# A change to a kernel

A Trainium2 kernel in raw Bass. Each change is traced through the code before it is run; then its result is given, and at the end why.

## The inputs

From the reference program:

~~~python
D_MODEL = 1024
BATCH = 1
SEQ = 1024
DEPTH = 1
DEC_BATCH = 8
DEC_SEQ = 1
PAST_LEN = 4096
PAGE_SIZE = 128
MLA_HEADS = 8
Q_LORA = 384
KV_LORA = 256
QK_NOPE = 64
QK_ROPE = 32
V_HEAD = 64
Q_BLOCK = 128
RET_HEADS = 4
RET_DK = 128
RET_DV = 256
RET_CHUNK = 128
PEER_HEADS = 8
N_KEYS = 128
N_EXPERTS = N_KEYS * N_KEYS
PEER_DQ = 256
PEER_TOPK = 16
PEER_BLOCK = 128
ROPE_BASE = 10000.0
EPS = 1e-6
IN_WIDTH = Q_LORA + KV_LORA + QK_ROPE + 2 * RET_HEADS * RET_DK + 2 * RET_HEADS * RET_DV + 2 * D_MODEL
kernel_name = 'hybrid_mla_retention_peer_step'
_drawn_inputs = setup_inputs
def setup_inputs(seed: int = 0) -> dict:
    key = jax.random.key(seed)
    ks = jax.random.split(key, 24)
    f32 = jnp.float32
    n_pages = PAST_LEN // PAGE_SIZE
    n_phys = (DEC_BATCH * n_pages * 5) // 4
    def nrm(k, shape, scale):
        return jax.random.normal(k, shape, f32) * scale
    def gain(k, shape):
        return 1.0 + 0.02 * jax.random.normal(k, shape, f32)
    page_table = jax.random.permutation(ks[5], n_phys)[: DEC_BATCH * n_pages].reshape(DEC_BATCH, n_pages).astype(jnp.int32)
    return {
        'x_prompt': nrm(ks[0], (BATCH, SEQ, D_MODEL), 1.0),
        'x_sample': nrm(ks[1], (DEC_BATCH, DEC_SEQ, D_MODEL), 1.0),
        'cache_ckv': nrm(ks[2], (DEPTH, n_phys, PAGE_SIZE, KV_LORA), 1.0),
        'cache_krope': nrm(ks[3], (DEPTH, n_phys, PAGE_SIZE, QK_ROPE), 1.0),
        'state_ret': nrm(ks[4], (DEPTH, DEC_BATCH, RET_HEADS, RET_DK, RET_DV), RET_DK ** -0.5),
        'page_table': page_table,
        'attn_norm_g': gain(ks[6], (DEPTH, D_MODEL)),
        'w_in': nrm(ks[7], (DEPTH, D_MODEL, IN_WIDTH), D_MODEL ** -0.5),
        'q_norm_g': gain(ks[8], (DEPTH, Q_LORA)),
        'w_uq': nrm(ks[9], (DEPTH, Q_LORA, MLA_HEADS * (QK_NOPE + QK_ROPE)), Q_LORA ** -0.5),
        'kv_norm_g': gain(ks[10], (DEPTH, KV_LORA)),
        'w_uk': nrm(ks[11], (DEPTH, KV_LORA, MLA_HEADS, QK_NOPE), KV_LORA ** -0.5),
        'w_uv': nrm(ks[12], (DEPTH, KV_LORA, MLA_HEADS, V_HEAD), KV_LORA ** -0.5),
        'ret_norm_g': gain(ks[13], (DEPTH, RET_HEADS * RET_DV)),
        'w_oa': nrm(ks[14], (DEPTH, MLA_HEADS * V_HEAD, D_MODEL), (MLA_HEADS * V_HEAD) ** -0.5),
        'w_ob': nrm(ks[15], (DEPTH, RET_HEADS * RET_DV, D_MODEL), (RET_HEADS * RET_DV) ** -0.5),
        'w_out': nrm(ks[16], (DEPTH, D_MODEL, D_MODEL), D_MODEL ** -0.5),
        'ffn_norm_g': gain(ks[17], (DEPTH, D_MODEL)),
        'peer_w_q': nrm(ks[18], (DEPTH, D_MODEL, PEER_HEADS * PEER_DQ), D_MODEL ** -0.5),
        'peer_sub_keys': nrm(ks[19], (DEPTH, 2, PEER_HEADS, N_KEYS, PEER_DQ // 2), (PEER_DQ // 2) ** -0.5),
        'peer_u': nrm(ks[20], (DEPTH, N_EXPERTS, D_MODEL), D_MODEL ** -0.5),
        'peer_v': nrm(ks[21], (DEPTH, N_EXPERTS, D_MODEL), PEER_HEADS ** -0.5),
        'final_norm_g': gain(ks[22], (D_MODEL,)),
    }
def setup_inputs(seed=0):
    import zlib
    import numpy as np
    out = dict(_drawn_inputs(seed))
    spreads = {}
    factors = {'cache_krope': 2.79,
     'q_norm_g': 8.0,
     'kv_norm_g': 2.738,
     'ret_norm_g': 10.425,
     'final_norm_g': 7.679,
     'ffn_norm_g': 4.343}
    for name, (base, spread) in spreads.items():
        noise = np.random.default_rng([zlib.crc32(name.encode()), seed]).standard_normal(out[name].shape)
        drawn = base * np.exp(spread * noise) if base else spread * noise
        out[name] = __import__('jax').numpy.asarray(drawn.astype(out[name].dtype))
    for name, factor in factors.items():
        out[name] = (out[name] * factor).astype(out[name].dtype)
    return out
~~~

## The kernel

This version passes the check below. Parts that the changes do not touch are left out, as marked.

~~~python
from contextlib import ExitStack
import numpy as np
import concourse.bass as bass
from concourse import mybir
ALU = mybir.AluOpType
ACT = mybir.ActivationFunctionType
F32 = mybir.dt.float32
I32 = mybir.dt.int32
U32 = mybir.dt.uint32
AX = mybir.AxisListType.X
ds = bass.ds
P = 128
EPS = 1e-6
ROPE_BASE = 10000.0
TOPK = 16
NEG = -1e30
# ... lines 17 to 19 left out
class Signal:
    def __init__(self, sem, per):
        self.sem, self.per = sem, per
    def wait(self, eng, t, k=None):
        value = t * self.per + (self.per if k is None else k)
        if isinstance(value, int) and value <= 0:
            return
        eng.wait_ge(self.sem, value)
class Link:
    def __init__(self, sem):
        self.sem, self.k = sem, 0
    def __call__(self, eng, ins):
        ins.then_inc(self.sem, 1)
        self.k += 1
        eng.wait_ge(self.sem, self.k)
# ... lines 35 to 37 left out
    def join(self, eng):
        eng.wait_ge(self.sem, self.k)
class Jobs:
    def __init__(self, filled, drained, order, banks, blocks, before=None):
# ... lines 42 to 51 stand in the diff
        return self.banks[self.at[t, name][i] % len(self.banks)]
    def may_fill(self, pe, t, name, i=0):
        j = self.at[t, name][i]
        if self.before is not None and j < len(self.banks):
            pe.wait_ge(self.before.drained, self.before.total)
        if j >= len(self.banks):
            pe.wait_ge(self.drained, j + 1 - len(self.banks))
    def wait_filled(self, eng, t, name, i=0):
        assert name not in self.blocks
        eng.wait_ge(self.filled, self.fills[t, name][i] + 1)
    def wait_drained(self, eng, t, name, i=0):
        if t >= 0:
            eng.wait_ge(self.drained, self.at[t, name][i] + 1)
def program(nc, a, out, const):
    _, SEQ, D = a["x_prompt"].shape
    NB = a["x_sample"].shape[0]
    _, NPHYS, PAGE, KVL = a["cache_ckv"].shape
    ROPE = a["cache_krope"].shape[3]
    _, _, RH, RDK, RDV = a["state_ret"].shape
    NPAGES = a["page_table"].shape[1]
# ... lines 72 to 74 left out
    VH = a["w_uv"].shape[3]
    _, _, PH, NK, PD = a["peer_sub_keys"].shape
    assert PAGE == P and NK == P and PD == P and RDK == P and D == 1024 and NB == 8
    HD = NOPE + ROPE
    T = SEQ // P
    KC = D // P
    QC = QL // P
    SCALE = float(HD) ** -0.5
    O_CKV, O_KR = QL, QL + KVL
    O_RQ = O_KR + ROPE
# ... lines 85 to 91 stand in the diff
    NA = len(stream)
    stream += [("uq", w_uq, c, min(BW, NH * HD - c)) for c in range(0, NH * HD, BW)]
    NU = len(stream) - NA
    for name, w, at, width in (("rg", w_in, O_RG, D), ("ob", w_ob, 0, D), ("oa", w_oa, 0, D), ("gate", w_in, O_GA, 2 * D),
                               ("out", w_out, 0, D), ("wq", w_q, 0, 2 * PH * PD)):
        stream += [(name, w, at + c, BW) for c in range(0, width, BW)]
    count = {}
    for name, _, _, _ in stream:
# ... lines 100 to 125 stand in the diff
        order += [(t, name) for name in ("uq", "rg", "ob", "oa", "gate", "out", "wq")]
# ... lines 127 to 134 stand in the diff
    def used_through(t, name, i):
        return sum(load_at[t, name, i])
    with ExitStack() as ctx:
        def sb(name, words, dt=F32):
            return ctx.enter_context(nc.sbuf_tensor(name, [P, words], dt))
        def sem(name):
            return ctx.enter_context(nc.semaphore(name))
        def signal(name, per=1):
            return Signal(sem(name), per)
# ... lines 144 to 150 stand in the diff
        q_gain_t = sb("q_gain_t", QC)
        ret_gain_t = sb("ret_gain_t", KC)
# ... lines 153 to 163 left out
        KV = sb("KV", max(NH * SEQ, NPAGES * KVL) + max(T * NH * VH, NPAGES * ROPE + 3072))
        VAT = max(NH * SEQ, NPAGES * KVL)
# ... lines 166 to 185 stand in the diff
        xr = [sb("xr0", D), sb("xr1", D)]
        diags = sb("diags", D)
# ... lines 188 to 192 left out
        xt = sb("xt", D)
        z = sb("z", O_RG)
        WK = sb("WK", max(4 * D, NPAGES * P) + 8)
        sc = [WK[:, 0:D], WK[:, 3 * D:4 * D]]
# ... lines 197 to 202 stand in the diff
        rqt, rqd, rkt, kd = (WK[:, i * 512:(i + 1) * 512] for i in range(4))
        at = WK[:, 3 * D:3 * D + 512]
        wide = sb("wide", 2 * D)
        t2, oret = wide[:, 0:D], wide[:, D:2 * D]
# ... lines 207 to 213 stand in the diff
        nr = sb("nr", 48)
        mx, nmx, sums = sb("mx", NH), sb("nmx", NH), sb("sums", NH)
# ... lines 216 to 261 left out
        bank = [PS[:, i * 512:(i + 1) * 512] for i in range(8)]
        const_in = sem("const_in")
        setup_in = sem("setup_in")
# ... lines 265 to 272 stand in the diff
        w_in_s = [sem(f"w_arrived{i}") for i in range(WSLOTS)]
        w_used = sem("w_used")
        def prob_groups(t):
            return -(-(t + 1) // 4)
        assert NU == 2
# ... lines 278 to 315 stand in the diff
        DS = Jobs(sem("s_dve_filled"), sem("s_dve_drained"), [(0, "out", 2), (0, "pscore", 1)], [PS[:, 4 * 512:6 * 512]],
                  blocks, DJ)
        x_normed = signal("x_normed")
# ... lines 319 to 327 left out
        pv_done = signal("pv_done")
# ... lines 329 to 334 left out
        merged = signal("merged")
        x2_normed = signal("x2_normed")
# ... lines 337 to 340 left out
        weighted = signal("weighted")
        committed = signal("committed")
# ... lines 343 to 348 stand in the diff
        v_dve_used = signal("v_dve_used")
        NPAIR = PH * TOPK
# ... lines 351 to 426 left out
        p_built = sem("p_built")
# ... lines 428 to 440 left out
        p_coefs = sem("p_coefs")
        p_summed = sem("p_summed")
# ... lines 443 to 450 stand in the diff
                    if n >= WSLOTS:
                        sp.wait_ge(w_used, n + 1 - WSLOTS)
                    at = (n % WSLOTS) * KPS * BW
# ... lines 454 to 459 stand in the diff
        def sp_residual(sp, t):
            sp.wait_ge(y_stored, 16 * max(t - 1, 0))
            if t == T:
                sp.dma_start(xr[t % 2][0:NB, :], a["x_sample"].rearrange("b s d -> (b s) d")).then_inc(xr_in.sem, 16)
            else:
                sp.dma_start(xr[t % 2][:, :], a["x_prompt"][0][ds(t * P, P), :]).then_inc(xr_in.sem, 16)
        def sp_front(sp, t, sample=False):
# ... lines 467 to 471 left out
            if sample:
                sp.dma_start(out["ckv_s"].rearrange("l b s c -> (l b s) c"), z[0:NB, O_CKV:O_KR]).then_inc(ckv_stored, 16)
                sp.dma_start(out["krope_s"].rearrange("l b s c -> (l b s) c"), knat[0:NB, NOPE:HD]).then_inc(ckv_stored, 16)
                sp_sample(sp)
            else:
                sp.dma_start(out["ckv_p"][0, 0].rearrange("n p c -> (n p) c")[ds(t * P, P), :],
                             z[:, O_CKV:O_KR]).then_inc(ckv_stored, 16)
                sp.dma_start(out["krope_p"][0, 0].rearrange("n p c -> (n p) c")[ds(t * P, P), :],
                             knat[:, NOPE:HD]).then_inc(ckv_stored, 16)
# ... lines 481 to 492 left out
        def sp_store_y(sp, t, n=P):
            y_ready.wait(sp, t)
            dst = (out["y_p"][0][ds(t * P, P), :] if n == P else out["y_s"].rearrange("b s d -> (b s) d"))
# ... lines 496 to 561 left out
            sp.dma_start(xload, a["x_prompt"][0][0:P, :]).then_inc(x_in.sem, 16)
# ... lines 563 to 590 left out
        def _(pool):
# ... lines 592 to 629 left out
        def transposes(J, t, pe, name, i, chunks, n=P, m=P):
            J.may_fill(pe, t, name, i)
            b = J.bank(t, name, i)
# ... lines 633 to 656 stand in the diff
                pe.wait_ge(w_in_s[n % WSLOTS], 16 * (n // WSLOTS + 1))
                if t == T:
                    w4 = wd // 4
                    for j in range(kn):
                        for q in range(4):
                            last = nc.tensor.matmul(bnk[32 * q:32 * (q + 1), 0:w4], lhs[:, (k0 + j) * P:(k0 + j) * P + 32],
                                                    wbuf[:, at + j * wd + q * w4:at + j * wd + (q + 1) * w4],
                                                    start=(k0 + j == 0), stop=(n == n0 + slots - 1 and j == kn - 1))
# ... lines 665 to 698 stand in the diff
            ret_gated.wait(pe, t)
            for i in range(2):
                transposes(J, tj, pe, "bT", i, [oret[:, (4 * i + k) * P:(4 * i + k + 1) * P] for k in range(4)])
            J.wait_drained(pe, tj, "bT", 1)
            for i in range(2):
                yield from pe_block(pe, J, t, "ob", i, t2)
        def pe_front(pe, t, sample=False):
            J, DD = (AS, DS) if sample else (A, DJ)
# ... lines 707 to 711 left out
            if not sample:
                J.wait_drained(pe, tj, "ckT")
# ... lines 714 to 867 left out
                last = nc.tensor.transpose(AS.bank(0, "qnT")[0:NOPE, h * NB:(h + 1) * NB], qb[0:NB, h * HD:h * HD + NOPE],
                                           ident[0:NB, 0:NB])
# ... lines 870 to 872 left out
                nc.tensor.transpose(AS.bank(0, "qrT")[0:ROPE, h * NB:(h + 1) * NB], qb[0:NB, h * HD + NOPE:(h + 1) * HD],
                                    ident[0:NB, 0:NB])
            krope_ready.wait(pe, T)
            nc.tensor.transpose(AS.bank(0, "qrT")[0:ROPE, NH * NB:(NH + 1) * NB], knat[0:NB, NOPE:HD],
                                ident[0:NB, 0:NB]).then_inc(AS.filled, 1)
# ... lines 878 to 948 left out
            def values(b):
                s_weight.wait(pe, b)
                s_pt.wait(pe, b)
                for c in range(NCH):
                    for j in range(4):
                        last = nc.tensor.matmul(bank[6][32 * j:32 * (j + 1), 0:KVL], WK[:, D + c * P + 32 * j:D + c * P + 32 * (j + 1)],
                                                page_at(b * NCH + c)[:, j * KVL:(j + 1) * KVL], start=(c == 0),
                                                stop=(c == NCH - 1 and j > 0))
                    last.then_inc(s_pv.sem, 1)
                if b == 0:
                    pe.wait_ge(s_flat, 16)
                nc.tensor.matmul(bank[6][0:32, 0:KVL], pnew4[:, 0:32], flat[:, b * KVL:(b + 1) * KVL], start=False,
                                 stop=True).then_inc(s_pv_new.sem, 1)
# ... lines 962 to 986 left out
        def pe_experts(pe):
            for step in range(STEPS):
                n = step - LAG
                if n >= 0 and on_pe[n]:
                    first = n - n % NPAIR
# ... lines 992 to 1003 left out
        def _(pe):
# ... lines 1005 to 1011 left out
            pe.wait_ge(KJ.drained, 4)
# ... lines 1013 to 1018 left out
            AS.wait_drained(pe, 0, "wq", 3)
            AS.wait_drained(pe, 0, "pqT", 3)
            DS.wait_drained(pe, 0, "pscore")
            pe.wait_ge(p_built, 3)
            nc.tensor.transpose(bank[0][:, 0:NB], p_owner, ident[0:NB, 0:NB]).then_inc(p_spread, 1)
# ... lines 1024 to 1027 left out
            for h in range(PH):
                pe.wait_ge(p_v_in[h], 16)
                for c in range(2):
# ... lines 1031 to 1074 stand in the diff
            for q in range(4):
                last = nc.scalar.activation(dst[0:NB, at_ + q * w4:at_ + (q + 1) * w4], b[32 * q:32 * q + NB, 0:w4], func, scale=scale)
            return last
        def act_gained(act, J, tj, name, i, dst, gain, count=4):
            J.wait_filled(act, tj, name, i)
            b = J.bank(tj, name, i)
            for k in range(count):
                g = count * i + k
                last = nc.scalar.activation(dst[:, g * P:(g + 1) * P], b[:, k * P:(k + 1) * P], ACT.Copy,
                                            scale=gain[:, g:g + 1])
            last.then_inc(J.drained, 1)
        def act_x_load(act, t):
            A.wait_drained(act, t - 1, "wq", 3)
# ... lines 1088 to 1135 stand in the diff
            for i in range(2):
                yield from act_block(act, J, t, tj, "ob", i,
                                     lambda b: act_into(oret, i * BW, b, BW, t))
        def act_front(act, t, sample=False):
# ... lines 1140 to 1144 left out
            act_drain(act, J, tj, "ckT", 0, lambda b: nc.scalar.activation(t2[:, 3 * P:5 * P], b[:, 0:2 * P], ACT.Copy))
            yield "lat"
            if not sample:
                act_drain(act, J, tj, "knat", 0, lambda b: nc.scalar.activation(
                    knat[:, :].rearrange("p (h d) -> p h d", h=NH)[:, :, 0:NOPE], b.rearrange("p (h d) -> p h d", h=NH), ACT.Copy))
                act_drain(act, J, tj, "value", 0, lambda b: nc.scalar.activation(
                    KV[:, ds(t * (NH * VH) + VAT, NH * VH)], b, ACT.Copy))
            for i in range(NU):
                if i == 1:
                    act_drain(act, J, tj, "rqT", 0, lambda b: nc.scalar.activation(rqt, b, ACT.Copy))
                    if not sample:
                        act_drain(act, J, tj, "rkT", 0, lambda b: nc.scalar.activation(rkt, b, ACT.Copy, scale=float(RDK) ** -0.5))
                wd = stream[NA + i][3]
# ... lines 1158 to 1166 left out
            def normed():
                ret_rstd.wait(act, t)
                for h in range(RH):
                    nc.scalar.activation(oret[:, h * RDV:(h + 1) * RDV], oret[:, h * RDV:(h + 1) * RDV], ACT.Identity,
                                         bias=rstat[:, RH + h:RH + h + 1],
                                         scale=rstat[:, 3 * RH + h:3 * RH + h + 1]).then_inc(ret_normed.sem, 1)
# ... lines 1173 to 1181 left out
            else:
                yield "reto"
                for i in range(2):
                    J.wait_filled(act, tj, "reto", i)
                    for h in (2 * i, 2 * i + 1):
                        last = nc.scalar.activation(oret[:, h * RDV:(h + 1) * RDV],
                                                    J.bank(tj, "reto", i)[:, (h % 2) * RDV:(h % 2 + 1) * RDV], ACT.Copy,
                                                    accum_out=rstat[:, h:h + 1])
# ... lines 1190 to 1204 left out
                for h in range(NH):
                    max_ready.wait(act, t, h + 1)
                    w = (t + 1) * P
                    nc.scalar.activation(sc[h % 2][:, 0:w], sc[h % 2][:, 0:w], ACT.Exp, bias=nmx[:, h:h + 1], scale=SCALE,
                                         accum_out=sums[:, h:h + 1]).then_inc(probs_ready.sem, 1)
# ... lines 1210 to 1215 left out
            if sample:
                yield from act_branch(act, J, t, tj)
            act_drain(act, J, tj, "ovT", 0, lambda b: nc.scalar.activation(t2[:, 0:512], b, ACT.Copy))
            for i in range(2):
                yield from act_block(act, J, t, tj, "oa", i,
# ... lines 1221 to 1228 stand in the diff
            for i in range(2):
                yield "out"
                if sample:
                    act.wait_ge(w_used, used_through(t, "out", i))
                    act_into(WK, i * BW, DS.bank(0, "out", i), BW, t).then_inc(s_out, 1)
                yield "out"
            for i in range(2):
                act_drain(act, J, tj, "x2T", i, lambda b: nc.scalar.activation(xt[:, 4 * i * P:4 * (i + 1) * P], b, ACT.Copy))
            yield "x2"
            DD = DS if sample else DJ
            def turned(i):
                if sample:
                    J.wait_filled(act, 0, "pqT", i)
                    act.wait_ge(p_built, 1)
                    for k in range(4):
                        h, c = 2 * i + k // 2, k % 2
                        at_ = 32 * (c * PH + h) + NB * (h % 4)
                        last = nc.scalar.activation(p_pad[:, at_:at_ + NB], J.bank(0, "pqT", i)[:, k * P:k * P + NB], ACT.Copy)
                    last.then_inc(J.drained, 1)
# ... lines 1248 to 1257 left out
            for i in range(4):
# ... lines 1259 to 1265 left out
                if sample:
                    act_into(z, i * BW, b, BW, t).then_inc(s_wq, 1)
                    act.wait_ge(s_wq, i + 1)
                    for k in range(4):
                        last = nc.scalar.activation(junk[0:NB, (i % 2) * BW + k * P:(i % 2) * BW + (k + 1) * P],
                                                    z[0:NB, i * BW + k * P:i * BW + (k + 1) * P], ACT.Square,
                                                    accum_out=ssq[0:NB, 4 * i + k:4 * i + k + 1])
                    last.then_inc(J.drained, 1)
                for k in range(0 if sample else 4):
                    nc.scalar.activation(junk[:, (i % 2) * BW + k * P:(i % 2) * BW + (k + 1) * P], b[:, k * P:(k + 1) * P], ACT.Square,
                                         accum_out=ssq[:, 4 * i + k:4 * i + k + 1])
# ... lines 1277 to 1381 left out
        V = nc.vector
        def rsqrt(dve, link, x, n, tmp):
            y, u = tmp[:, 0:n], tmp[:, n:2 * n]
            link(dve, V.tensor_scalar(y.bitcast(I32), x.bitcast(I32), -0.5, RSQRT_MAGIC, ALU.mult, ALU.add))
            for _ in range(3):
                link(dve, V.scalar_tensor_tensor(out=u, in0=y, scalar=-0.5, in1=y, op0=ALU.mult, op1=ALU.mult))
                link(dve, V.tensor_tensor(u, u, x, ALU.mult))
                link(dve, V.scalar_tensor_tensor(out=y, in0=u, scalar=1.5, in1=y, op0=ALU.add, op1=ALU.mult))
            return y
# ... lines 1391 to 1405 left out
        def top_step(link, step, src, width, vals, idx, groups):
            for g in groups:
# ... lines 1408 to 1414 left out
                elif step == "second":
                    link.mark(V.max(vals[:, hi], s))
                else:
# ... lines 1418 to 1443 stand in the diff
            link(dve, V.tensor_tensor_reduce(out=knat[:, 0:KVL], in0=z[:, O_CKV:O_KR], in1=z[:, O_CKV:O_KR], scale=1.0,
                                             scalar=0.0, op0=ALU.mult, op1=ALU.add, accum_out=stat[:, 2:3]))
            link.mark(V.tensor_scalar(stat[:, 1:2], stat[:, 1:2], 1.0 / QL, EPS, ALU.mult, ALU.add))
# ... lines 1447 to 1491 left out
            else:
# ... lines 1493 to 1497 left out
                V.tensor_tensor(at, DD.bank(tj, "retA")[:, 0:512], decay_t[:, :], ALU.mult).then_inc(DD.drained, 1)
# ... lines 1499 to 1511 left out
                ins.then_inc(DD.drained, 1)
                rstd()
            if sample:
# ... lines 1515 to 1521 stand in the diff
                V.scalar_tensor_tensor(out=oret[:, :], in0=z[:, D:2 * D], scalar=0.5, in1=oret[:, :], op0=ALU.mult,
                                       op1=ALU.mult).then_inc(ret_gated.sem, 1)
            if not sample:
                for h in range(NH):
# ... lines 1526 to 1531 left out
                    V.tensor_tensor_reduce(out=sc[h % 2][:, 0:w], in0=DD.bank(tj, "score", h)[:, 0:w], in1=maskb[:, 0:w],
                                           scale=1.0, scalar=NEG * 2, op0=ALU.add, op1=ALU.max,
                                           accum_out=mx[:, h:h + 1]).then_inc(DD.drained, 1)
# ... lines 1535 to 1543 left out
                pv_done.wait(dve, t)
# ... lines 1545 to 1548 left out
            else:
                for i in range(4):
                    yield "rg"
                gated()
                for i in range(4):
# ... lines 1554 to 1560 stand in the diff
            yield "merge"
            for i in range(2):
                yield "out"
                xr_in.wait(dve, t)
                half = slice(i * 512, (i + 1) * 512)
                if sample:
                    dve.wait_ge(s_out, i + 1)
                    V.tensor_tensor(xin[0:NB, half], WK[0:NB, half], xin[0:NB, half], ALU.add).then_inc(DD.drained, 1)
                else:
                    dve.wait_ge(w_used, used_through(t, "out", i))
                    V.tensor_tensor(xin[:, half], DD.bank(tj, "out", i)[:, 0:512], xin[:, half], ALU.add).then_inc(DD.drained, 1)
                yield "out"
            DD.wait_drained(dve, tj, "out", 1)
            link(dve, V.tensor_tensor_reduce(out=WK[:, 0:D], in0=xin[:, :], in1=xin[:, :], scale=1.0, scalar=0.0, op0=ALU.mult,
# ... lines 1575 to 1581 stand in the diff
                groups = [c * PH + 2 * i + k for c in range(2) for k in range(2)]
# ... lines 1583 to 1597 left out
            if t == T - 1:
                V.memset(xload, 0.0).then_inc(s_zero, 1)
# ... lines 1600 to 1611 left out
            for i in range(2):
                half = sv[:, i * PH * TOPK:(i + 1) * PH * TOPK].rearrange("p (h k) -> p h k", h=PH)
# ... lines 1614 to 1664 left out
            yield "linA"
            yield "end"
# ... lines 1667 to 1672 stand in the diff
                          ident[0:NB, 0:NB].unsqueeze(1).broadcast_to([NB, TOPK, NB])).then_inc(p_built, 1)
            for i in range(8):
                yield "wq"
            AS.wait_drained(dve, 0, "wq", 3)
# ... lines 1677 to 1706 left out
            first, second = p_lists[lists, TOPK:2 * TOPK], p_second[lists, TOPK:2 * TOPK]
            dif, at_, row, col, part = ts_[lists, 0:TOPK], tf[lists, 0:TOPK], i0[lists, 0:TOPK], i1[lists, 0:TOPK], tq[lists, 0:TOPK]
# ... lines 1709 to 1713 left out
            for which, (op, edges, table, dst) in enumerate(((ALU.is_ge, starts16, dif, row), (ALU.is_equal, iota16, second, col))):
                if which == 1:
                    half = dif
# ... lines 1717 to 1920 left out
        def act_experts(act):
            for step in range(STEPS):
                if step % TOPK == 0 and TOPK <= step <= T * NPAIR:
                    g = step // TOPK - 1
                    gelu_in.wait(act, 0, g + 1)
                    nc.scalar.activation(gb_[:, :], ga_[:, :], ACT.Tanh, scale=GELU_C).then_inc(gelu_tanh.sem, 1)
# ... lines 1927 to 1937 left out
        def _(act):
            n = 0
# ... lines 1940 to 1946 stand in the diff
                             (uv[:, :].rearrange("p (k c) -> p k c", k=2), a["w_uv"][0].rearrange("(k p) h n -> p k (h n)", p=P)),
                             ):
                act.dma_start(dst, src).then_inc(const_in, 16)
                n += 16
            with nc.allow_non_contiguous_dma("gains are read once, one value per partition"):
                for dst, src in ((q_gain_t, a["q_norm_g"]), (ret_gain_t, a["ret_norm_g"])):
                    act.dma_start(dst[:, :], src[0].rearrange("(k p) -> p k", p=P)).then_inc(const_in, 16)
# ... lines 1954 to 1961 left out
            act.wait_ge(const_in, 16 * CONST_LOADS)
            for i in range(4):
                KJ.wait_filled(act, 0, "keys", i)
                nc.scalar.activation(keys_t[:, 4 * i * P:4 * (i + 1) * P], KJ.bank(0, "keys", i), ACT.Copy).then_inc(KJ.drained, 1)
# ... lines 1966 to 1975 left out
        def _(dve):
# ... lines 1977 to 1999 left out
LAST_ON_DVE, LAST_ON_PE = (74, 74), (17, 52)
# ... lines 2001 to 2007 stand in the diff
        'w_uq', 'kv_norm_g', 'w_uk', 'w_uv', 'ret_norm_g', 'w_oa', 'w_ob', 'w_out', 'ffn_norm_g', 'peer_w_q',
# ... lines 2009 to 2034 left out
def kernel(**inputs):
# ... lines 2036 to 2045 left out
    _, seq, d = inputs["x_prompt"].shape
    nb = inputs["x_sample"].shape[0]
    _, _, page, kvl = inputs["cache_ckv"].shape
    rope = inputs["cache_krope"].shape[3]
    _, _, rh, rdk, rdv = inputs["state_ret"].shape
# ... lines 2051 to 2058 left out
    out = {n: nc.dram_tensor(f"out_{n}_dram", s, _mybir.dt.from_np(_np.dtype("float32")), kind="ExternalOutput").ap()
           for n, s in outs.items()}
# ... lines 2061 to 2063 left out
~~~

## The check

Each version is built for the chip and then run in the instruction-level simulator with its race detector on. The run must end, and the outputs must be finite and agree with the reference within bounds. A version can fail by a data race, a semaphore race, a deadlock, NaN or inf, wrong values, a read of memory that it has not written, or a refusal by the build. The simulator fills memory that was never written with NaN and refuses most reads of bytes that still belong to an earlier tile. The race detector takes semaphore waits and drains, with what follows from them, as order. Queue order serves between TensorE's matmuls and transposes, except in the row-tile case below; on another engine it does not order a compute instruction's write after an earlier compute instruction's read, whatever the distance. It also counts as data races, when nothing orders them, two engines on one PSUM bank and 32-partition quadrant, reads included; two matmuls from different row tiles of one tiling mode into one bank and quadrant; and two Pool instructions in which different Q7 cores both read or both write the same 16 partitions, the cores being counted from each operand's start partition. A wait on an engine's compute instruction covers its earlier compute instructions. Most reads of SBUF or PSUM bytes last written under another tensor's name are refused, padding included.

## Change 1, to the kernel above

~~~diff
--- before.py
+++ after.py
@@ -42,10 +42,9 @@
         self.filled, self.drained, self.banks, self.before, self.blocks = filled, drained, banks, before, blocks
         self.at, self.fills, self.total, fills = {}, {}, 0, 0
         for t, name, n in order:
-            for i in (range(n) if isinstance(n, int) else n):
-                at = self.at.setdefault((t, name), {})
-                at[len(at) if isinstance(n, int) else i] = self.total
-                self.fills.setdefault((t, name), {})[len(at) - 1 if isinstance(n, int) else i] = fills
+            for _ in range(n):
+                self.at.setdefault((t, name), []).append(self.total)
+                self.fills.setdefault((t, name), []).append(fills)
                 self.total += 1
                 fills += 0 if name in blocks else 1
     def bank(self, t, name, i=0):
@@ -85,7 +84,7 @@
     O_RV = O_RQ + 2 * RH * RDK
     O_RG = O_RV + RH * RDV
     O_GA = O_RG + RH * RDV
-    RING = 8
+    RING = 9
     w_in, w_uq, w_oa, w_ob, w_out, w_q = (a[n][0] for n in ("w_in", "w_uq", "w_oa", "w_ob", "w_out", "peer_w_q"))
     BW = 512
     stream = [("linA", w_in, c, min(BW, O_RG - c)) for c in range(0, O_RG, BW)]
@@ -100,26 +99,6 @@
         count[name] = count.get(name, 0) + 1
     WSLOTS = 4
     KPS = 2
-    def first(n):
-        return range(count[n])
-    SHARED = {2: {"linA": first("linA"), "rg": first("rg"), "gate": first("gate")},
-              4: {"linA": first("linA"), "rg": first("rg"), "gate": range(2)},
-              6: {"linA": first("linA")},
-              T: {"linA": first("linA")}}
-    def shared(t, name, i):
-        return i in SHARED.get(t, {}).get(name, ())
-    def whole(t):
-        return all(shared(t, name, i) for name in ("linA", "rg", "gate") for i in first(name))
-    x_loaded = [t for t in range(T + 1) if not whole(t)]
-    norm_order = []
-    for t in range(T + 1):
-        norm_order += [("own", t)] if t in x_loaded else []
-        norm_order += [("next", t + 1)] if t not in SHARED and t + 1 in SHARED else []
-    kept = {}
-    for t in SHARED:
-        for name in ("linA", "rg", "gate"):
-            for i in SHARED[t].get(name, ()):
-                kept[t, name, i] = len(kept)
     loads, load_at = [], {}
     order = [(0, "linA")]
     for t in range(T + 1):
@@ -127,8 +106,6 @@
         order += [(t + 1, "linA")] if t < T else []
     for t, part in order:
         for i, (name, w, c, wd) in enumerate(b for b in stream if b[0] == part):
-            if shared(t, name, i):
-                continue
             k = w.shape[0] // P
             load_at[t, name, i] = len(loads), -(-k // KPS)
             loads += [(t, name, w, k0, min(KPS, k - k0), c, wd) for k0 in range(0, k, KPS)]
@@ -144,7 +121,6 @@
         def grid(ap, n):
             return ap.rearrange("p (a b) -> p a b", a=n)
         ident = sb("ident", P)
-        ffn_gain = sb("ffn_gain", D)
         final_gain = sb("final_gain", D)
         kv_gain = sb("kv_gain", KVL)
         attn_gain_t = sb("attn_gain_t", KC)
@@ -166,20 +142,6 @@
         key_t = KV[:, 0:NH * SEQ].rearrange("p (h s) -> p h s", h=NH)
         value = KV[:, VAT:VAT + T * NH * VH].rearrange("p (t c) -> p t c", t=T)
         state = sb("state", RH * RDV)
-        def key_place(j, half):
-            return key_t[:, 4 * half:4 * half + 4, j * P:(j + 1) * P]
-        def value_place(j):
-            return value[:, j, :]
-        homes = {2: {"linA": [key_place(3, 0), key_place(3, 1), key_place(4, 0), key_place(4, 1), value_place(4), value_place(3)],
-                     "rg": [key_place(5, 0), key_place(5, 1)],
-                     "gate": [key_place(6, 0), key_place(6, 1), key_place(7, 0), key_place(7, 1)]},
-                 4: {"linA": [value_place(4), key_place(5, 0), key_place(5, 1), key_place(6, 0), key_place(6, 1), value_place(5)],
-                     "rg": [key_place(7, 0), key_place(7, 1)],
-                     "gate": [value_place(6), value_place(7)]},
-                 6: {"linA": [key_place(6, 0), key_place(6, 1), key_place(7, 0), key_place(7, 1), value_place(6), value_place(7)]},
-                 T: {"linA": [KV[96:96 + NB, D + i * BW:D + (i + 1) * BW] for i in range(NA)]}}
-        next_x = {2: key_t[:, :, 2 * P:3 * P], 4: key_t[:, :, 4 * P:5 * P], 6: key_t[:, :, 5 * P:6 * P],
-                  T: KV[96:96 + NB, 0:D].rearrange("p (k d) -> p k d", k=KC)}
         rows = sb("rows", RING * D)
         wbuf = sb("wbuf", WSLOTS * KPS * BW)
         px = sb("px", D)
@@ -197,6 +159,7 @@
         pt = WK[:, D:2 * D]
         maskb = WK[:, 2 * D:3 * D]
         xn2 = maskb
+        ffn_gain = WK[:, D:2 * D]
         xload = WK[:, 3 * D:4 * D]
         oa = WK[:, 3 * D:4 * D]
         rqk = WK[:, 3 * D:4 * D]
@@ -207,7 +170,6 @@
         qb = sb("qb", NH * HD)
         knat = sb("knat", NH * HD)
         qt = sb("qt", NH * P)
-        xs_t = qt[:, 0:KC * NB]
         ropeb = sb("ropeb", 3 * (RDK // 2) + 3 * (ROPE // 2))
         rt = sb("rt", 2 * NH * ROPE)
         stat = sb("stat", 16)
@@ -265,8 +227,6 @@
         first_in = sem("first_in")
         zeroed = sem("zeroed")
         x_in = signal("x_in", 16)
-        next_x_in = signal("next_x_in", 16)
-        taken = sem("taken")
         rope_in = signal("rope_in", 16)
         mask_in = signal("mask_in", 16)
         xr_in = signal("xr_in", 16)
@@ -278,38 +238,23 @@
         a_names = [("xT", 2), ("linA", NA), ("qlT", 1), ("ckT", 1), ("knat", 1), ("value", 1), ("uq", 1), ("rqT", 1),
                    ("rkT", 1), ("uq", 1), ("reto", 2), ("keyT", 2), ("qT", 2), ("probT", None), ("rg", 2), ("bT", 2),
                    ("ob", 2), ("ovT", 1), ("oa", 2), ("gate", 4), ("mT", 2), ("x2T", 2)] + [("wq", 1), ("pqT", 1)] * 4
-        beside_of = {"linA": "next linA", "rg": "next rg", "gate": "next gate"}
-        blocks = set(count) | set(beside_of.values())
-        def filled_with(t, name, i):
-            if shared(t, name, i):
-                return []
-            return [(t, name, (i,))] + ([(t, beside_of[name], (i,))] if shared(t + 1, name, i) else [])
-        def first_stage(t):
-            if t in SHARED:
-                return [(t, "xT", 2)] if t in x_loaded else []
-            jobs = [(t, "xT", 2)] + ([(t, "next xT", 2)] if t + 1 in SHARED else [])
-            return jobs + [job for i in range(NA) for job in filled_with(t, "linA", i)]
-        a_order = first_stage(0)
+        blocks = set(count)
+        a_order = [(0, "xT", 2), (0, "linA", NA)]
         for t in range(T):
             for n, c in a_names[2:]:
-                if n == "gate":
-                    a_order += [job for i in range(c) for job in filled_with(t, n, i)]
-                    continue
                 if n != "probT":
                     a_order += [(t, n, c)] if n not in ("rg", "bT", "ob") else []
                     continue
                 for h in range(NH):
                     a_order += [(t, "probT", prob_groups(t))]
-                    if h in (1, 3):
-                        a_order += filled_with(t, "rg", h // 2)
-                    a_order += [(t, *job) for job in {4: [("bT", 2)], 5: [("ob", 1)], 7: [("ob", 1)]}.get(h, [])]
-            a_order += first_stage(t + 1) if t + 1 < T else []
+                    a_order += [(t, *job) for job in {1: [("rg", 1)], 3: [("rg", 1)], 4: [("bT", 2)], 5: [("ob", 1)], 7: [("ob", 1)]}.get(h, [])]
+            a_order += [(t + 1, n, c) for n, c in a_names[:2]] if t + 1 < T else []
         A = Jobs(sem("act_filled"), sem("act_drained"), a_order, bank[0:3], blocks)
         DJ = Jobs(sem("dve_filled"), sem("dve_drained"),
                  [(t, n, c) for t in range(T) for n, c in (("retA", 1), ("stateU", 1), ("score", NH), ("out", 2), ("pscore", 4))],
                  [PS[:, 4 * 512:6 * 512]], blocks)
         KJ = Jobs(sem("keys_filled"), sem("keys_drained"), [(0, "keys", 4)], bank[4:8], blocks)
-        s_names = [("xT", 2), ("qlT", 1), ("ckT", 1), ("uq", 1), ("rqT", 1), ("uq", 1), ("qnT", 1), ("qrT", 1),
+        s_names = [("xT", 2), ("linA", NA), ("qlT", 1), ("ckT", 1), ("uq", 1), ("rqT", 1), ("uq", 1), ("qnT", 1), ("qrT", 1),
                    ("ukT", 4), ("qabs", 1), ("rg", 2), ("bT", 2), ("ob", 2), ("ovT", 1), ("oa", 2), ("gate", 4),
                    ("mT", 2), ("x2T", 2)] + [("wq", 1), ("pqT", 1)] * 4
         AS = Jobs(sem("s_act_filled"), sem("s_act_drained"), [(0, n, c) for n, c in s_names], bank[0:2], blocks, A)
@@ -343,6 +288,7 @@
         ckv_stored = sem("ckv_stored")
         fd = Link(sem("front_steps"))
         pdl = Link(sem("expert_steps"))
+        gain_in = signal("gain_in", 16)
         row_in = [sem(f"row_arrived{i}") for i in range(RING)]
         u_used = signal("u_used", P)
         v_pe_used = signal("v_pe_used")
@@ -443,8 +389,6 @@
         block = ctx.enter_context(nc.Block())
         def sp_blocks(sp, t, name):
             for i in range(count[name]):
-                if shared(t, name, i):
-                    continue
                 n0, k = load_at[t, name, i]
                 for n in range(n0, n0 + k):
                     _, _, w, k0, kn, c, wd = loads[n]
@@ -454,6 +398,9 @@
                     sp.dma_start(wbuf[:, at:at + kn * wd].rearrange("p (k c) -> p k c", k=kn),
                                  w[k0 * P:(k0 + kn) * P, c:c + wd].rearrange("(k p) c -> p k c", p=P)
                                  ).then_inc(w_in_s[n % WSLOTS], 16)
+                if name == "out" and i == 0:
+                    merged.wait(sp, t)
+                    sp.dma_start(ffn_gain, a["ffn_norm_g"].broadcast_to([P, D])).then_inc(gain_in.sem, 16)
         def sp_rope(sp, t):
             q_roped.wait(sp, t - 1)
             sp.dma_start(ropeb[:, :], const["rope"][ds(t * P, P), :]).then_inc(rope_in.sem, 16)
@@ -633,24 +580,12 @@
             for k, src in enumerate(chunks):
                 last = nc.tensor.transpose(b[0:m, k * n:(k + 1) * n], src, ident[0:n, 0:n])
             last.then_inc(J.filled, 1)
-        def next_lhs(t, k):
-            if t + 1 == T:
-                return xs_t[:, k * NB:(k + 1) * NB]
-            return next_x[t + 1][:, k]
         def pe_block(pe, J, t, name, i, lhs, bnk=None):
-            if shared(t, name, i):
-                yield name
-                yield name
-                return
             n0, slots = load_at[t, name, i]
             tj = 0 if t == T else t
             if bnk is None:
                 J.may_fill(pe, tj, name, i)
                 bnk = J.bank(tj, name, i)[:, 0:loads[n0][6]]
-            other = None
-            if shared(t + 1, name, i):
-                J.may_fill(pe, t, beside_of[name], i)
-                other = J.bank(t, beside_of[name], i)[0:P if t + 1 < T else NB, 0:loads[n0][6]]
             for n in range(n0, n0 + slots):
                 _, _, _, k0, kn, _, wd = loads[n]
                 at = (n % WSLOTS) * KPS * BW
@@ -665,34 +600,19 @@
                 for j in range(kn if t < T else 0):
                     last = nc.tensor.matmul(bnk, lhs[:, (k0 + j) * P:(k0 + j + 1) * P], wbuf[:, at + j * wd:at + (j + 1) * wd],
                                             start=(k0 + j == 0), stop=(n == n0 + slots - 1 and j == kn - 1))
-                for j in range(kn if other is not None else 0):
-                    last = nc.tensor.matmul(other, next_lhs(t, k0 + j), wbuf[:, at + j * wd:at + (j + 1) * wd],
-                                            start=(k0 + j == 0), stop=(n == n0 + slots - 1 and j == kn - 1))
                 last.then_inc(w_used, 1)
                 if slots == 4 and n == n0 + 1:
                     yield name
             yield name
         def pe_linA(pe, t):
             J, tj = (AS, 0) if t == T else (A, t)
-            if t in x_loaded:
-                x_normed.wait(pe, norm_order.index(("own", t)))
-                for i in range(2):
-                    transposes(J, tj, pe, "xT", i, [xload[:, (4 * i + k) * P:(4 * i + k + 1) * P] for k in range(4)])
-                if t not in SHARED and t + 1 in SHARED:
-                    x_normed.wait(pe, norm_order.index(("next", t + 1)))
-                    for i in range(2):
-                        A.may_fill(pe, t, "next xT", i)
-                        b, n, q = A.bank(t, "next xT", i), (P if t + 1 < T else NB), (0 if t + 1 < T else 96)
-                        for k in range(4):
-                            last = nc.tensor.transpose(b[:, k * n:(k + 1) * n], next_x[t + 1][:, 4 * i + k], ident[q:q + n, q:q + n])
-                        last.then_inc(A.filled, 1)
+            x_normed.wait(pe, t)
+            for i in range(2):
+                transposes(J, tj, pe, "xT", i, [xload[:, (4 * i + k) * P:(4 * i + k + 1) * P] for k in range(4)])
             yield "xT"
-            if t in x_loaded:
-                J.wait_drained(pe, tj, "xT", 1)
-                if t not in SHARED and t + 1 in SHARED:
-                    A.wait_drained(pe, t, "next xT", 1)
+            J.wait_drained(pe, tj, "xT", 1)
             for i in range(NA):
-                yield from pe_block(pe, A, t, "linA", i, xt)
+                yield from pe_block(pe, J, t, "linA", i, xt)
         def pe_branch(pe, J, t, tj):
             for i in range(2):
                 yield from pe_block(pe, J, t, "rg", i, xt)
@@ -1031,44 +951,16 @@
                     last = nc.tensor.matmul(bank[4 + c][0:NB, :], p_selc[:, h * NB:(h + 1) * NB], p_v[h][:, c * 512:(c + 1) * 512],
                                             start=(h == 0), stop=(h == PH - 1))
             last.then_inc(p_summed, 1)
-        def like(ap, place):
-            return ap if len(place.shape) == 2 else ap.rearrange("p (a b) -> p a b", a=4)
-        def act_keep(act, t, name, i):
-            if shared(t + 1, name, i):
-                wd = loads[load_at[t, name, i][0]][6]
-                place, b = homes[t + 1][name][i], A.bank(t, beside_of[name], i)
-                if len(place.shape) == 2:
-                    place = place[:, 0:wd]
-                nc.scalar.activation(place, like(b[0:place.shape[0], 0:wd], place), ACT.Copy).then_inc(A.drained, 1)
-        def act_block(act, J, t, tj, name, i, emit, ready=None):
-            if shared(t, name, i):
-                yield name
-                if ready is not None:
-                    ready()
-                A.wait_drained(act, t - 1, beside_of[name], i)
-                emit(homes[t][name][i]).then_inc(taken, 1)
-                yield name
-                return
+        def act_block(act, J, t, tj, name, i, emit):
             if load_at[t, name, i][1] == 4:
                 yield name
             act.wait_ge(w_used, used_through(t, name, i))
             emit(J.bank(tj, name, i)).then_inc(J.drained, 1)
-            act_keep(act, t, name, i)
             yield name
-        def wait_block(eng, J, t, tj, name):
-            last = {shared(t, name, i): i for i in range(count[name])}
-            if True in last:
-                eng.wait_ge(taken, kept[t, name, last[True]] + 1)
-            if False in last:
-                J.wait_drained(eng, tj, name, last[False])
         def act_drain(act, J, tj, name, i, emit):
             J.wait_filled(act, tj, name, i)
             emit(J.bank(tj, name, i)).then_inc(J.drained, 1)
         def act_into(dst, at_, b, wd, t, func=ACT.Copy, scale=1.0):
-            if len(b.shape) == 3:
-                return nc.scalar.activation(dst[:, at_:at_ + wd].rearrange("p (a b) -> p a b", a=4), b, func, scale=scale)
-            if b.shape[0] == NB:
-                return nc.scalar.activation(dst[0:NB, at_:at_ + wd], b[:, 0:wd], func, scale=scale)
             if t < T:
                 return nc.scalar.activation(dst[:, at_:at_ + wd], b[:, 0:wd], func, scale=scale)
             w4 = wd // 4
@@ -1088,48 +980,24 @@
             if t == T:
                 act.wait_ge(s_zero, 1)
                 act.dma_start(xload[0:NB, :], a["x_sample"].rearrange("b s d -> (b s) d")).then_inc(x_in.sem, 16)
-            elif t in x_loaded:
+            else:
                 act.dma_start(xload, a["x_prompt"][0][ds(t * P, P), :]).then_inc(x_in.sem, 16)
-            if t in SHARED:
-                return
-            if t + 1 == T:
-                act.dma_start(KV[96:96 + NB, 0:D], a["x_sample"].rearrange("b s d -> (b s) d")).then_inc(next_x_in.sem, 16)
-            elif t + 1 in SHARED:
-                act.wait_ge(taken, sum(b <= t for b, _, _ in kept))
-                act.dma_start(next_x[t + 1], a["x_prompt"][0][ds((t + 1) * P, P), :].rearrange("p (k d) -> p k d", k=KC)
-                              ).then_inc(next_x_in.sem, 16)
         def act_linA(act, t):
-            if t in x_loaded:
-                J, tj = (AS, 0) if t == T else (A, t)
-                for i in range(2):
-                    act_gained(act, J, tj, "xT", i, xt, attn_gain_t)
-                for i in range(2 if t not in SHARED and t + 1 in SHARED else 0):
-                    A.wait_filled(act, t, "next xT", i)
-                    b, n = A.bank(t, "next xT", i), (P if t + 1 < T else NB)
-                    for k in range(4):
-                        last = nc.scalar.activation(next_lhs(t, 4 * i + k), b[:, k * n:(k + 1) * n], ACT.Copy,
-                                                    scale=attn_gain_t[:, 4 * i + k:4 * i + k + 1])
-                    last.then_inc(A.drained, 1)
+            J, tj = (AS, 0) if t == T else (A, t)
+            for i in range(2):
+                act_gained(act, J, tj, "xT", i, xt, attn_gain_t)
             yield "xT"
             for i in range(NA):
                 wd = stream[i][3]
-                yield from act_block(act, A, t, t, "linA", i,
+                yield from act_block(act, J, t, tj, "linA", i,
                                      lambda b: act_into(z, i * BW, b, wd, t))
         def act_branch(act, J, t, tj):
             for i in range(2):
                 yield "rg"
-                if shared(t, "rg", i):
-                    act.wait_ge(ckv_stored, 32 * (t + 1))
-                    A.wait_drained(act, t - 1, "next rg", i)
-                    b = homes[t]["rg"][i]
-                    act_into(z, i * BW, b, BW, t, ACT.Tanh, 0.5)
-                    act_into(z, D + i * BW, b, BW, t).then_inc(taken, 1)
-                else:
-                    act.wait_ge(w_used, used_through(t, "rg", i))
-                    b = J.bank(tj, "rg", i)
-                    act_into(z, i * BW, b, BW, t, ACT.Tanh, 0.5)
-                    act_into(z, D + i * BW, b, BW, t).then_inc(J.drained, 1)
-                    act_keep(act, t, "rg", i)
+                act.wait_ge(w_used, used_through(t, "rg", i))
+                b = J.bank(tj, "rg", i)
+                act_into(z, i * BW, b, BW, t, ACT.Tanh, 0.5)
+                act_into(z, D + i * BW, b, BW, t).then_inc(J.drained, 1)
                 yield "rg"
             for i in range(2):
                 act_gained(act, J, tj, "bT", i, t2, ret_gain_t)
@@ -1221,8 +1089,7 @@
                                      lambda b: act_into(oa, i * BW, b, BW, t))
             for i in range(4):
                 yield from act_block(act, J, t, tj, "gate", i,
-                                     lambda b: act_into(WK, i * BW, b, BW, t, ACT.Tanh, 0.5),
-                                     lambda: pv_done.wait(act, t))
+                                     lambda b: act_into(WK, i * BW, b, BW, t, ACT.Tanh, 0.5))
             for i in range(2):
                 act_drain(act, J, tj, "mT", i, lambda b: nc.scalar.activation(t2[:, 4 * i * P:4 * (i + 1) * P], b, ACT.Copy, scale=0.5))
             yield "merge"
@@ -1418,26 +1285,18 @@
                     link.mark(V.max_index(idx[:, hi], vals[:, hi], s))
         def dve_x_norm(dve, t):
             link = fd
-            if t not in x_loaded:
-                return
-            x_in.wait(dve, x_loaded.index(t))
-            dve_normalised(dve, link, xload, WK[:, 0:D], slice(0, P))
-            if t not in SHARED and t + 1 in SHARED:
-                next_x_in.wait(dve, t // 2)
-                rows_ = slice(0, P) if t + 1 < T else slice(96, 96 + NB)
-                dve_normalised(dve, link, next_x[t + 1], grid(WK[rows_, 0:D], KC), rows_)
-        def dve_normalised(dve, link, x, scratch, rows_):
-            link(dve, V.tensor_tensor_reduce(out=scratch, in0=x, in1=x, scale=1.0, scalar=0.0, op0=ALU.mult,
-                                             op1=ALU.add, accum_out=stat[rows_, 0:1]))
-            link(dve, V.tensor_scalar(stat[rows_, 0:1], stat[rows_, 0:1], 1.0 / D, EPS, ALU.mult, ALU.add))
-            r = rsqrt(dve, link, stat[rows_, 0:1], 1, nr[rows_, :])
-            V.tensor_scalar(x, x, r, None, ALU.mult).then_inc(x_normed.sem, 1)
+            x_in.wait(dve, t)
+            link(dve, V.tensor_tensor_reduce(out=WK[:, 0:D], in0=xload, in1=xload, scale=1.0, scalar=0.0, op0=ALU.mult,
+                                             op1=ALU.add, accum_out=stat[:, 0:1]))
+            link(dve, V.tensor_scalar(stat[:, 0:1], stat[:, 0:1], 1.0 / D, EPS, ALU.mult, ALU.add))
+            r = rsqrt(dve, link, stat[:, 0:1], 1, nr)
+            V.tensor_scalar(xload, xload, r, None, ALU.mult).then_inc(x_normed.sem, 1)
         def dve_front(dve, t, sample=False):
             J, DD = (AS, DS) if sample else (A, DJ)
             tj = 0 if sample else t
             link = fd
             xin = xr[t % 2]
-            wait_block(dve, A, t, t, "linA")
+            J.wait_drained(dve, tj, "linA", NA - 1)
             rope_in.wait(dve, t)
             link.mark(V.tensor_tensor_reduce(out=rt[:, 0:QL], in0=z[:, 0:QL], in1=z[:, 0:QL], scale=1.0, scalar=0.0,
                                              op0=ALU.mult, op1=ALU.add, accum_out=stat[:, 1:2]))
@@ -1515,7 +1374,7 @@
                 yield from dve_sample(dve)
             yield "keys"
             def gated():
-                wait_block(dve, J, t, tj, "rg")
+                J.wait_drained(dve, tj, "rg", 1)
                 ret_normed.wait(dve, t)
                 link(dve, V.scalar_tensor_tensor(out=z[:, D:2 * D], in0=z[:, 0:D], scalar=1.0, in1=z[:, D:2 * D], op0=ALU.add,
                                                  op1=ALU.mult))
@@ -1554,7 +1413,7 @@
                     yield "ob"
             for name in ["oa"] * 2 + ["gate"] * 8:
                 yield name
-            wait_block(dve, J, t, tj, "gate")
+            J.wait_drained(dve, tj, "gate", 3)
             link.mark(V.scalar_tensor_tensor(out=oa, in0=WK[:, 0:D], scalar=1.0, in1=oa, op0=ALU.add, op1=ALU.mult))
             link(dve, V.scalar_tensor_tensor(out=oret[:, :], in0=WK[:, D:2 * D], scalar=1.0, in1=oret[:, :], op0=ALU.add, op1=ALU.mult))
             V.tensor_tensor(oa, oa, oret[:, :], ALU.add).then_inc(merged.sem, 1)
@@ -1575,7 +1434,8 @@
                                              op1=ALU.add, accum_out=stat[:, 3:4]))
             link(dve, V.tensor_scalar(stat[:, 3:4], stat[:, 3:4], 1.0 / D, EPS, ALU.mult, ALU.add))
             r = rsqrt(dve, link, stat[:, 3:4], 1, nr)
-            V.scalar_tensor_tensor(out=xn2, in0=xin[:, :], scalar=r, in1=ffn_gain[:, :], op0=ALU.mult,
+            gain_in.wait(dve, t)
+            V.scalar_tensor_tensor(out=xn2, in0=xin[:, :], scalar=r, in1=ffn_gain, op0=ALU.mult,
                                    op1=ALU.mult).then_inc(x2_normed.sem, 1)
             yield "x2"
             def choose(i, part):
@@ -1667,6 +1527,7 @@
         def dve_sample_lists(dve):
             link = fd
             n, lists = PH * NB, slice(0, PH * NB)
+            x2_normed.wait(dve, T)
             V.memset(p_pad, 0.0).then_inc(p_built, 1)
             V.memset(p_one, 1.0).then_inc(p_built, 1)
             V.tensor_copy(p_owner.rearrange("p (k b) -> p k b", b=NB),
@@ -1940,7 +1801,6 @@
             for dst, src in ((decay_t[:, :], const["decay"]), (q_decay[:, :], const["q_decay"]),
                              (k_decay[:, :], const["k_decay"]), (iota16[:, :], const["iota16"]), (diag8[:, :], const["diag8"]),
                              (ret_eye[:, :], const["ret_eye"]),
-                             (ffn_gain[:, :], a["ffn_norm_g"].broadcast_to([P, D])),
                              (final_gain[:, :], a["final_norm_g"].rearrange("(a d) -> a d", a=1).broadcast_to([P, D])),
                              (kv_gain[:, :], a["kv_norm_g"].broadcast_to([P, KVL])),
                              (uk[:, :].rearrange("p (k c) -> p k c", k=2), a["w_uk"][0].rearrange("(k p) h n -> p k (h n)", p=P)),
@@ -2001,7 +1861,7 @@
 PAGE_SLOTS = 16
 CORNER = ((0, 1, 16, 0), (1, 3, 8, 16), (4, 4, 4, 40), (8, 8, 1, 56))
 NCAND = 64
-CONST_LOADS = 13
+CONST_LOADS = 12
 VECTOR_TURNS = ((0, 7), (47, 51), (63, 64))
 LAG = 20
 _INS = ['x_prompt', 'x_sample', 'cache_ckv', 'cache_krope', 'state_ret', 'page_table', 'attn_norm_g', 'w_in', 'q_norm_g',
~~~

### Trace

**Step 1. Hunks in order.**
- `Jobs`: `at` and `fills` become lists; all counts are plain integers.
- `RING` 8 to 9: `rows` and `row_in` grow by one slot.
- `SHARED`, `norm_order` and `kept` go, as does the skip in the load list: every block of every tile is loaded.
- `ffn_gain` stops being a tensor and becomes `WK[:, D:2 * D]`.
- `homes`, `next_x`, `xs_t`, `next_x_in` and `taken` go; `gain_in` comes.
- Job lists: the "next" jobs go and `s_names` gains `("linA", NA)`.
- `sp_blocks`: a gain DMA after the loads of block `out` 0.
- PE and ACT block code: the shared branches go; `linA` uses `J`.
- DVE: `x_in.wait(dve, t)`, plain `wait_drained`, `gain_in.wait`, and a wait at the head of `dve_sample_lists`.
- The gain leaves the constant loads; 13 becomes 12.

**Step 2. Space and semaphores.** `rows` grows by D words (4096 bytes) and `ffn_gain` gives D words back, so the sum is unchanged. Semaphores: `row_arrived8` and `gain_in` come, `next_x_in` and `taken` go, net zero.

**Step 3. Constants.** Does 12 match? The printed list now has six tables, `final_gain`, `kv_gain`, `uk`, `uv` and two gains: 6 + 2 + 2 + 2 = 12. With `ffn_gain` it was 13. `act.wait_ge(const_in, 16 * CONST_LOADS)` is met by all of them and by no fewer.

**Step 4. Job numbering.** In A, tile 0 has xT at 0 and 1, and linA at 2 to 7. O_RG = 672 + 1024 + 1024 = 2720, so NA is 6 and the last width is 160. Bank j % 3: linA 0 in bank 2, linA 1 in bank 0. `may_fill` for j = 3 waits for drained 1. The interleaved `("rg", 1)` entries append twice, so `at[t, "rg"]` has indices 0 and 1; `uq` likewise. `"probT", None` never reaches `Jobs`, because the loop substitutes `prob_groups(t)`. Fills skip `blocks`, which are all the weight names, and ACT meets those by `w_used`. The numbers agree with the order PE fills for an unshared tile.

**Step 5. The sample tile's linA on AS.** Its jobs are xT 0, 1 and linA 2 to 7, on two banks. For j = 0 and 1 PE waits `self.before.drained` at A's total, so banks 0 and 1 are free of the last tile. For j = 2 PE waits drained 1. Does the wide layout suit 160 columns? w4 = 40; PE writes `bnk[32q:32(q+1), 0:40]`, and ACT reads `b[32 * q:32 * q + NB, 0:w4]` into z at q * 40. The four pieces tile 160. `lhs[:, ... + 32]` reads xt, filled in full width by `act_gained`. ACT waits `used_through(T, "linA", i)`, and DVE waits `J.wait_drained(dve, 0, "linA", 5)`, which is AS drained 8. All parties name the same set. Rows past NB in z keep finite data of tile T-1.

**Step 6. Waits that left with the sharing.** `x_normed.wait(pe, t)` needs t + 1, and DVE now posts exactly one per tile. `x_in` gets one load from SP for tile 0 and one per later tile from ACT, each after `A.wait_drained(act, t - 1, "wq", 3)`; tile T also waits `s_zero`. Waits 16, 32, ... 144 match. The removed `ckv_stored` wait guarded only the shared rg branch, and `pv_done` only the shared gate branch, both of which lacked a `w_used` wait. Is z still protected before rg writes it? The printed unshared branch has only `w_used`; whatever orders the ckv store before it stands in lines left out. Tiles 0, 1, 3, 5, 6, 7 and T already used that branch unshared for rg, and tiles 2 and 4 now have the same instruction sequence. No new dependence is visible there. For gate, the PE matmul that posts `w_used` follows the PE reads of probabilities, so ACT's write to `WK[:, 0:2D]` comes after them.

**Step 7. Can SP hang on `merged.wait(sp, t)`?** SP has issued the four loads of `out` 0 before it. `merged` needs oa and gate, whose loads precede `out` in `order`. Loads for `out` 0 wait `w_used` of gate chunks, which PE supplies without `merged`. `out` 1 and wq come after the wait, and nothing on the path to `merged` needs them. The residual is first needed at `xr_in.wait`, after `merged`. The body that orders SP's calls is left out; on the printed stream no cycle closes.

**Step 8. What does the gain DMA overwrite?** `WK[:, D:2D]` also holds `pt`, `rkt`, `kd` and gate columns 2 and 3. DVE reads the gate part in the `link` that updates oret. `link` waits for completion, and then `V.tensor_tensor(oa, ...)` posts `merged`. ACT's writes were drained before that by the gate wait. PE's reads of `pt`, `rkt` and `kd` precede gate's matmuls. So the DMA follows every earlier printed access.

**Step 9. Between DMA and reader.** Sample `out` writes `WK[0:NB, 0:D]`, and the squares go to `WK[:, 0:D]`: both below D. `xn2` is `WK[:, 2D:3D]`. DVE then does `gain_in.wait(dve, t)`, which is 16(t + 1). Tile 0: 16, tile 4: 80, tile T: 144. Only one gain DMA is in flight, since the next waits `merged(t + 1)`, which DVE posts after having passed the earlier wait. The Trainium skill's DMA page says that only the full increment means all data landed, and here each wait names the full count. All 128 partitions are loaded, so the sample reads no unwritten row. Operands are fp32 in SBUF, legal for VectorE, all starting in partition 0's quadrant.

**Step 10. After the reader.** Who writes D:2D next? ACT's `rkt` for t + 1 follows its x2T drain, whose transposes wait `x2_normed`. DVE's selection needs pscore, which follows the same chain. A DVE write with no such wait would race with the read of the gain, as queue order does not serve. `dve_sample_lists` starts with memsets of `p_pad` and `p_one`, whose places are in lines left out; `x2_normed.wait(dve, T)` now stands before them. Could that wait block DVE on itself? It needs 9 posts, the last from `dve_front` before `yield "x2"`; ACT uses `p_built` only in `turned`, after x2. The call site is not printed, but a start after x2 fits both. The next gain DMA follows by `merged`.

**Step 11. Ring of 9.** The gather lines are left out, so their indexing cannot be traced. The declared arrays both scale by `RING`, and an odd ring matters only if a slot's parity were assumed; nothing printed shows that.

**Step 12. Weighing.** The removed sharing leaves the path that other tiles already took, with counts that agree. The riskiest new access is the gain DMA into `WK[:, D:2 * D]`; `merged.wait(sp, t)` closes it in front and `gain_in.wait(dve, t)` behind. What is left is unseen use of the ring size and of scratch in that quarter of WK. The forecast is that the version passes, with a data race on that scratch as the likeliest alternative.

Verdict before the run: it passes the check (chance of passing: 83 in 100).

### Result

The version passed the check. It also gave the right result on a Trainium2 chip.

## Why change 1 passed

A near version failed with a data race:

~~~text
RaceCondition: Single-core race (core 0)
WRITE(WK) without proper synchronization with prior op READ(WK) which is DVE instruction #5459, but this WRITE is only synchronized with DVE instructions through #5458.
Prior Instruction I-41030 : DVE TensorScalarPtr wait:S[gain_in]>=144 out=[dt.float32@WK_set+2048:[[4104, 128], [1, 1024]]] in=[dt.float32@xr0_set:[[1024, 128], [1, 1024]], dt.float32@nr_set:[[48, 128], [1, 1]], dt.float32@WK_set+1024:[[4104, 128], [1, 1024]]] op0=AluOpType.mult reverse0=False op1=AluOpType.mult reverse1=False apply_transpose=False is_tensor_scalar_addr=False is_scalar_tensor_tensor=True is_tensor_tensor_scan=False negate_second_output=False  update:S[x2_normed]++1
[cut]
~~~

From that version to this one:

~~~diff
--- before.py
+++ after.py
@@ -1528,4 +1528,5 @@
             link = fd
             n, lists = PH * NB, slice(0, PH * NB)
+            x2_normed.wait(dve, T)
             V.memset(p_pad, 0.0).then_inc(p_built, 1)
             V.memset(p_one, 1.0).then_inc(p_built, 1)
~~~

The change moves `ffn_gain` from its own tensor into `WK[:, D:2 * D]`. The easiest place to break is the write that follows its last read on the sample tile. `dve_front` ends its normalisation with the `scalar_tensor_tensor` that reads `ffn_gain` and posts `x2_normed`. It is a bare `then_inc`, not a `link`, so DVE itself does not wait for it.

`dve_sample_lists` then starts with `V.memset(p_pad, 0.0)` and `V.memset(p_one, 1.0)` on the same engine. The added `x2_normed.wait(dve, T)` asks for 9 posts, the ninth being that read's.

Without the line, the near version raced: a WRITE(WK) against DVE #5459, which waits `gain_in` >= 144 and reads `WK_set+1024`. The write was ordered only through #5458, likely the last `link` step of `rsqrt`. The writer is cut from the message; it is likely the `p_pad` or `p_one` memset, whose places are not printed.

The deciding rule is the check's: outside TensorE, queue order does not order a compute instruction's write after an earlier compute instruction's read. In the kernel before the change the gain was a separate tensor, so this instruction did not read that part of WK.

The DMA side is held by `merged.wait(sp, t)` before and `gain_in.wait(dve, t)` after. The chip run of this version was right; the near version on a chip is not run.

The trace in hindsight. The forecast was right. Step 10 decided it: it named an unwaited DVE write after the gain read as a race, and found `x2_normed.wait(dve, T)` with its 9 posts. Step 12 ranked the gain DMA as the riskiest access instead; the near version shows that the write after the read was the tighter place.

The recounts hold: 12 constants, widths ending in 160, linA jobs 2 to 7, AS drained 8, and gain waits of 16, 80 and 144.

Steps 6, 7, 10 and 11 rested in part on left-out lines: the ckv store's order, SP's call order, where `p_pad` lies and the ring's indexing. The pass settles them for the check; the near message shows that a later write does fall in WK's reused part.

To carry over. When a constant moves into a scratch region, list every later writer of that region on the reader's own engine too, and find the wait or drain that covers the last read, since outside TensorE the check does not take queue order for a compute instruction's write after an earlier compute instruction's read.
